# A change to a kernel

A Trainium2 kernel in Tile. Each change is traced through the code before it is run; then its result is given, and at the end why.

## The inputs

From the reference program:

~~~python
D_MODEL = 2048
BATCH = 1
SEQ = 256
DEPTH = 1
GRID_W = 64
MIX_W = D_MODEL
RWKV_W = MIX_W // 2
ATTN_W = MIX_W - RWKV_W
HEAD_DIM = 64
RWKV_HEADS = RWKV_W // HEAD_DIM
ATTN_Q_HEADS = ATTN_W // HEAD_DIM
ATTN_KV_HEADS = 4
KV_GROUPS = ATTN_Q_HEADS // ATTN_KV_HEADS
KV_W = ATTN_KV_HEADS * HEAD_DIM
DECAY_LORA = 96
AAA_LORA = 96
GATE_LORA = 256
GN_EPS = 64e-5
ROPE_THETA = 10000.0
ROPE_AXIS_DIM = HEAD_DIM // 2
Q_BLOCK = 128
NORM_EPS = 1e-6
PEER_HEADS = 8
PEER_KEY_DIM = 256
PEER_HALF = PEER_KEY_DIM // 2
N_KEYS = 128
N_EXPERTS = N_KEYS * N_KEYS
PEER_TOPK = 16
PEER_CHUNK = 128
RWKV_SPLITS = (RWKV_W, 2 * RWKV_W, 3 * RWKV_W,
               3 * RWKV_W + DECAY_LORA, 3 * RWKV_W + 2 * DECAY_LORA,
               3 * RWKV_W + 2 * DECAY_LORA + AAA_LORA, 3 * RWKV_W + 2 * DECAY_LORA + 2 * AAA_LORA)
RWKV_COLS = 3 * RWKV_W + 2 * DECAY_LORA + 2 * AAA_LORA + GATE_LORA
IN_SPLITS = (RWKV_COLS, RWKV_COLS + ATTN_W, RWKV_COLS + ATTN_W + KV_W)
def setup_inputs(seed: int = 0) -> dict:
    key = jax.random.key(seed)
    ks = jax.random.split(key, 32)
    L, D, C = DEPTH, D_MODEL, RWKV_W
    nrm = lambda k, shape, scale: jax.random.normal(k, shape, jnp.float32) * scale
    return {
        "x": nrm(ks[0], (BATCH, SEQ, D), 1.0),
        "w_in": nrm(ks[1], (L, D, IN_COLS), D ** -0.5),
        "mu_prev": jax.random.uniform(ks[2], (L, RWKV_COLS), jnp.float32, 0.0, 0.5),
        "mu_next": jax.random.uniform(ks[3], (L, RWKV_COLS), jnp.float32, 0.0, 0.5),
        "w0": jax.random.uniform(ks[4], (L, 2, C), jnp.float32, -6.0, -1.0),
        "w2": nrm(ks[5], (L, 2, DECAY_LORA, C), 0.5 * DECAY_LORA ** -0.5),
        "a0": nrm(ks[6], (L, 2, C), 0.1),
        "a2": nrm(ks[7], (L, 2, AAA_LORA, C), AAA_LORA ** -0.5),
        "g2": nrm(ks[8], (L, GATE_LORA, C), GATE_LORA ** -0.5),
        "k_k": 0.85 + nrm(ks[9], (L, C), 0.05),
        "k_a": 1.0 + nrm(ks[10], (L, C), 0.05),
        "r_k": nrm(ks[11], (L, RWKV_HEADS, HEAD_DIM), 0.1),
        "lnx_w": 1.0 + nrm(ks[12], (L, C), 0.02),
        "lnx_b": nrm(ks[13], (L, C), 0.01),
        "q_norm_w": 1.0 + nrm(ks[14], (L, HEAD_DIM), 0.02),
        "k_norm_w": 1.0 + nrm(ks[15], (L, HEAD_DIM), 0.02),
        "w_out": nrm(ks[16], (L, MIX_W, D), MIX_W ** -0.5),
        "norm1_w": 1.0 + nrm(ks[17], (L, D), 0.02),
        "norm2_w": 1.0 + nrm(ks[18], (L, D), 0.02),
        "w_pq": nrm(ks[19], (L, D, PEER_HEADS * PEER_KEY_DIM), D ** -0.5),
        "sub_keys": nrm(ks[20], (L, PEER_HEADS, 2, N_KEYS, PEER_HALF), PEER_HALF ** -0.5),
        "u_tab": nrm(ks[21], (L, N_EXPERTS, D), D ** -0.5),
        "v_tab": nrm(ks[22], (L, N_EXPERTS, D), 0.1),
        "normf_w": 1.0 + nrm(ks[23], (D,), 0.02),
    }
def setup_inputs(seed=0):
    import zlib
    import numpy as np
    out = dict(_drawn_inputs(seed))
    spreads = {}
    factors = {'w2': 5.91,
     'a0': 3.881,
     'k_k': 13.094,
     'k_a': 2.672,
     'lnx_w': 32.976,
     'lnx_b': 59.427,
     'q_norm_w': 8.0,
     'k_norm_w': 8.0,
     'norm1_w': 3.825,
     'norm2_w': 34.085,
     'normf_w': 8.29}
    for name, (base, spread) in spreads.items():
        noise = np.random.default_rng([zlib.crc32(name.encode()), seed]).standard_normal(out[name].shape)
        drawn = base * np.exp(spread * noise) if base else spread * noise
        out[name] = __import__('jax').numpy.asarray(drawn.astype(out[name].dtype))
    for name, factor in factors.items():
        out[name] = (out[name] * factor).astype(out[name].dtype)
    return out
~~~

## The kernel

This version passes the check below. Parts that the changes do not touch are left out, as marked.

~~~python
import math
import numpy as np
import concourse.bass as bass
import concourse.tile as tile
from concourse import mybir
F = mybir.dt.float32
R = mybir.dt.float32r
BF = mybir.dt.bfloat16
U32 = mybir.dt.uint32
I32 = mybir.dt.int32
AF = mybir.ActivationFunctionType
OP = mybir.AluOpType
AX = mybir.AxisListType
PSUM = bass.MemoryType.PSUM
DRAM = bass.MemoryType.DRAM
PRM = {}
_o = 0
for _n, _w in (("mp", 30), ("mn", 30), ("w0", 16), ("a0", 16), ("kk", 8), ("ka", 8), ("rk", 8),
               ("lw", 8), ("lb", 8), ("qn", 1), ("kn", 1), ("n1", 16), ("n2", 16)):
    PRM[_n] = (_o, _w)
    _o += _w
NPRM = _o
CST = {}
_o = 0
for _n, _w in (("ident", 128), ("ones", 128), ("bones", 128), ("ml", 64), ("mr", 64),
               ("md", 32), ("h01", 2), ("carry", 256), ("iota", 128)):
    CST[_n] = (_o, _w)
    _o += _w
NCST = _o
RAWB = 4
NSB = 26
AHEAD = 3
ROUTE = 21
IRATE = (3, 4)
STEP = 2000
EXPC = float(np.exp(-0.5))
def constants():
    c = np.zeros((128, NCST), np.float32)
    def put(n, v):
        o, w = CST[n]
        c[:, o:o + w] = v.reshape(128, w)
    p = np.arange(128)
    h, l = p // 64, p % 64
    j = np.arange(64)
    put("ident", np.eye(128))
    put("ones", np.ones((128, 128)))
    put("bones", (h[:, None] == h[None]).astype(float))
    put("ml", (l[:, None] < j[None]).astype(float))
    put("mr", (l[:, None] <= j[None]).astype(float))
    put("md", -(l[:, None] % 32 < np.arange(32)[None]).astype(float))
    put("h01", np.stack([l < 32, l >= 32], 1).astype(float))
    put("carry", np.tile((np.arange(256) % 64 != 0).astype(float), (128, 1)))
    rot = np.zeros((128, 128))
    for q in range(128):
        b = q % 32
        if b < 16:
            rot[q + 16, q] = -1.0
        else:
            rot[q - 16, q] = 1.0
    swp = np.zeros((128, 128))
    swp[p, (p + 64) % 128] = 1.0
    t = np.arange(256)
    inv = (np.float32(10000.0) ** (-np.arange(0, 32, 2, dtype=np.float32) / np.float32(32))).astype(np.float32)
    ang = np.zeros((128, 256), np.float32)
    for q in range(128):
        pos = (t // 64 if (q % 64) < 32 else t % 64).astype(np.float32)
        ang[q] = pos * inv[q % 16]
    put("iota", np.tile(np.arange(128.0), (128, 1)))
    return c, np.concatenate([rot, swp, np.cos(ang), np.sin(ang)], 1).astype(np.float32)
def layout(i):
# ... lines 71 to 84 left out
    def put(n, v):
        a, wd = PRM[n]
        prm[:v.shape[0], a:a + wd] = v
# ... lines 88 to 99 left out
    put("qn", np.tile(f("q_norm_w")[0], 2)[:, None])
    put("kn", np.tile(f("k_norm_w")[0], 2)[:, None])
# ... lines 102 to 106 left out
    o["l2"] = np.ascontiguousarray(l2.transpose(2, 1, 0, 3))
    o["g2"] = np.ascontiguousarray(f("g2")[0].reshape(2, 128, 4, 256).transpose(2, 1, 0, 3))
    o["wout"] = np.ascontiguousarray(f("w_out")[0].reshape(16, 128, 16, 128).transpose(2, 1, 0, 3))
    o["wpq"] = np.ascontiguousarray(f("w_pq")[0].reshape(16, 128, 16, 128).transpose(2, 1, 0, 3))
# ... lines 111 to 115 left out
class Counted:
    def __init__(self, engine):
        self.engine, self.n = engine, 0
    def __getattr__(self, name):
        f = getattr(self.engine, name)
        def run(*args, **kw):
            size = lambda x: math.prod(x.shape[1:]) if hasattr(x, "shape") else 0
            self.n += 60 + max(map(size, args[:2]))
            return f(*args, **kw)
        return run
def body(tc, a, out, dbg={}):
    nc = tc.nc
    V, S, G, T = Counted(nc.vector), nc.scalar, nc.gpsimd, nc.tensor
    open_pools = []
    def pool(name, bufs=1, space=None, side=None):
        kw = {k: v for k, v in (("space", space), ("side", side)) if v is not None}
        if space is None or space == PSUM:
            kw["reuse_waits"] = "tile"
        c = tc.tile_pool(name=name, bufs=bufs, **kw)
        p = c.__enter__()
        open_pools.append((p, c))
        return p
    def close(*ps_):
        for q in ps_:
            i = [x[0] for x in open_pools].index(q)
            open_pools.pop(i)[1].__exit__(None, None, None)
    def tap(name, t):
        if name in dbg:
            nc.sync.dma_start(dbg[name], t)
    def mm(o, l, r, start=True, stop=True):
        T.matmul(o, l, r, start=start, stop=stop, skip_group_check=True)
    def act(o, i, f=AF.Copy, **kw):
        S.activation(o, i, f, **kw)
    def tt(e, o, x, y, op):
        e.tensor_tensor(o, x, y, op=op)
    const = pool("const")
    cst = const.tile([128, NCST], F)
    prm = const.tile([128, NPRM], F)
    nc.sync.dma_start(prm, a["prm"])
    C = lambda n: cst[:, CST[n][0]:CST[n][0] + CST[n][1]]
    Pm = lambda n, j=0, w=1: prm[:, PRM[n][0] + j:PRM[n][0] + j + w]
    ident, ones, bones = C("ident"), C("ones"), C("bones")
    der = const.tile([128, 30 + 16 + 16 + 8 + 8], F)
# ... lines 159 to 170 left out
    rstdb = const.tile([128, 256], F)
    xtp = pool("xtp", side="right")
    def hole(k, shape, dt=F):
        return (xtp if k < 4 else ldp).tile(shape, dt, name=f"h{k}")
    yp = pool("yp", side="right")
    sgl = yp.tile([128, 2, 256], F)
    def mm3(ps, sH, sL, mH, mL, start, stop):
        mm(ps, sH, mH, start, False)
        mm(ps, sH, mL, False, False)
        mm(ps, sL, mH, False, stop)
    def rsqrt(pool_, o, x, n, scale, add, guard=None):
        w = pool_.tile([128, 4, n], F, name=f"rs{n}")
# ... lines 183 to 187 left out
        for it in range(3):
            tt(V, q, y, y, OP.mult)
            tt(V, q, q, h, OP.mult)
            V.scalar_tensor_tensor(o if it == 2 else y, q, 1.5, y, op0=OP.add, op1=OP.mult)
        if guard is not None:
            V.tensor_scalar(o, o, guard, None, op0=OP.min)
    def spread(p, s):
        for b in range(2):
            T.transpose(p[:, b * 128:(b + 1) * 128], s[:, b], ident)
    pp = pool("pp", 2, PSUM)
    ps = pool("ps", 1, PSUM)
    NB = {"pr": 2, "pt": 1, "pc": 3}
    def bank(tag="pr"):
        return ps.tile([128, 512], F, name=tag, bufs=NB[tag])
    def pj(w=256):
        return pp.tile([128, w], F, name="pj")
    two = lambda p: p.rearrange("p (a b) -> p a b", a=2)
    stp = pool("st2")
    todo, raws, hl = [], {}, {}
    at_ = {"load": 0, "split": 0, "use": 0}
    def load_piece():
        i = at_["load"]
        raws[i] = stp.tile([128, 8, 128], F, name="raw", bufs=RAWB)
        todo[i][0](raws[i])
        at_["load"] += 1
    def split_piece():
        i = at_["split"]
        raw = raws.pop(i)
        H = stp.tile([128, 8, 128], R, name="wH", bufs=AHEAD + 1)
        L = stp.tile([128, 8, 128], R, name="wL", bufs=AHEAD + 1)
        act(H, raw)
        tt(todo[i][2], L, raw, H.bitcast(F), OP.subtract)
        hl[i] = (H, L)
        at_["split"] += 1
    def go():
        i = at_["use"]
        while at_["load"] < min(len(todo), i + AHEAD + RAWB):
            if at_["load"] >= at_["split"] + RAWB:
                split_piece()
            load_piece()
        while at_["split"] < min(len(todo), i + AHEAD + 1):
            split_piece()
        todo[i][1](*hl.pop(i))
        at_["use"] += 1
    def from_rows(src):
        return lambda raw: nc.sync.dma_start(raw, src)
    tasks = []
    def step():
        V.n = 0
        for t in list(tasks):
            tasks.remove(t)
            if next(t, StopIteration) is not StopIteration:
                tasks.append(t)
            if V.n >= STEP:
                break
    xp, done, zs, sgl_, tl_ = {}, set(), {}, [], []
    def x_block(n, c, evict):
        def use(H, L):
            if c == 0:
                xp[n] = bank()[:, :256] if n == 24 else pj()
            for k in range(8):
                mm3(xp[n], H[:, k], L[:, k], xS[:, c + k, 0], xS[:, c + k, 1], c + k == 0, c + k == 15)
            if c:
                tasks.append(evict(n, xp.pop(n)))
        return from_rows(a["win"][n, :, c:c + 8, :]), use, V
    def shift(n, p, zs):
        z = pools.get("at2", wk).tile([128, 256], F, name="z", bufs=2)
        tt(V, z, p, rstdb, OP.mult)
        act(zs, z, AF.Identity, scale=c0[:, n:n + 1])
        yield
        V.scalar_tensor_tensor(zs[:, 1:], z[:, :-1], Pm("mp", n), zs[:, 1:], op0=OP.mult, op1=OP.add)
        V.scalar_tensor_tensor(zs[:, :-1], z[:, 1:], Pm("mn", n), zs[:, :-1], op0=OP.mult, op1=OP.add)
    def ev_lora(n, p):
        if n == 24:
            tl_.append(wk.tile([128, 4, 256], F, name="tl"))
        t = tl_[0][:, n - 24] if n < 28 else sgl[:, n - 28]
        yield from shift(n, p, t)
        yield
        if n < 26:
            act(t, t, AF.Tanh)
        if n == 27:
            done.add("tl")
        elif n > 27:
            act(t, t, AF.Tanh, scale=0.5)
            G.tensor_scalar(t, t, 0.5, 0.5, op0=OP.mult, op1=OP.add)
            done.add(n)
    def ev_unit(n, p):
        nm, u, i = "rkv"[n // 8], n % 8 // 2, n % 2
        if i == 0:
            zs[nm, u] = wk.tile([128, 2, 256], F, name="z" + nm, bufs=2)
        yield from shift(n, p, zs[nm, u][:, i])
        done.add((n,))
    def ev_attn(n, p):
        g = (n - 30) // 2
        if g not in zA:
            zA[g] = (at if g in (0, 4) else pools["at2"]).tile([128, 2, 256], F, name=f"zA{g}")
        tt(V, zA[g][:, n % 2], p, rstdb, OP.mult)
        done.add((n,))
        yield
    pv2, vA, zA, pools = [], [], {}, {}
    def v_piece(c):
        def use(H, L):
            if c == 0:
                pv2.extend(pj() for _ in range(2))
                vA.append(at.tile([128, 2, 256], F, name="vA"))
            H, L = (t.rearrange("p (a b) n -> p a (b n)", b=2) for t in (H, L))
            for k in range(4):
                kk_ = 4 * c + k
                for b in range(2):
                    s = slice(b * 128, (b + 1) * 128)
                    mm3(pv2[b], xS[:, kk_, 0, s], xS[:, kk_, 1, s], H[:, k], L[:, k], kk_ == 0, kk_ == 15)
            if c == 3:
                for b in range(2):
                    act(vA[0][:, b], pv2[b], AF.Identity, scale=rstd[:, b])
                done.add("V")
        return (lambda raw: nc.sync.dma_start(raw.rearrange("p (a b) n -> p a (b n)", b=2),
                                              a["wv"][:, 4 * c:4 * c + 4, :])), use, V
    def out_attn(n):
        def use(H, L):
            p = pj()
            for k in range(8):
                mm3(p, H[:, k], L[:, k], yS[0][:, 8 + k, 0], yS[0][:, 8 + k, 1], k == 0, k == 7)
            tasks.append(add_out([(n, p)]))
        return from_rows(a["wout"][n, :, 8:16, :]), use, V
    def add_out(ps_):
        for n, p in ps_:
            tt(V, x2(n), p, x2(n), OP.add)
        yield
    def two_rows(m, c):
        def load(raw):
            nc.sync.dma_start(raw.rearrange("p (n k) m -> p n k m", n=2),
                              a["wout"][2 * m:2 * m + 2, :, c:c + 4, :].rearrange("n p k m -> p n k m"))
        return load
    def out_scan(m):
        def use(H, L):
            o = []
            for i in range(2):
                p = pj()
                for k in range(4):
                    mm3(p, H[:, 4 * i + k], L[:, 4 * i + k], yS[0][:, k, 0], yS[0][:, k, 1], k == 0, k == 3)
                o.append((2 * m + i, p))
            tasks.append(add_out(o))
        return two_rows(m, 0), use, V
    sqs = {}
    def square_sum(n):
        for b in range(2):
            mm(pss[:, b:b + 1], sqs[n][:, b * 128:(b + 1) * 128], ones[:, 0:1], n + b == 3, n == 15)
    def late(m):
        def use(H, L):
            for i in range(2):
                n = 2 * m + i
                p = bank()[:, :256] if n % 2 else pj()
                for k in range(4):
                    mm3(p, H[:, 4 * i + k], L[:, 4 * i + k], yS[0][:, 4 + k, 0], yS[0][:, 4 + k, 1], k == 0, k == 3)
                if n:
                    rest(n - 1)
                tt(V, x2(n), p, x2(n), OP.add)
                act(hh[:, n, 0], x2(n), AF.Copy, scale=Pm("n2", n))
                if n % 4 == 0:
                    sq[0] = s2p.tile([128, 4, 256], F, name="sq", bufs=2)
                act(sq[0][:, n % 4], x2(n), AF.Square)
        return two_rows(m, 4), use, V
    def rest(n):
        V.scalar_tensor_tensor(hh[:, n, 1], x2(n), Pm("n2", n), hh[:, n, 0].bitcast(F), op0=OP.mult, op1=OP.subtract)
        if n % 4 == 3:
            sqs[n] = s2p.tile([128, 256], F, name="sm", bufs=2)
            V.tensor_reduce(sqs[n], sq[0].rearrange("p k t -> p t k"), axis=AX.X, op=OP.add)
    sq = [None]
    LOW = -3.4e38
    qs, qp = {}, {}
    def wide(p, H, L, c):
        for k in range(8):
            mm(p, H[:, k], hh[:, c + k].rearrange("p x t -> p (x t)"), c + k == 0, False)
            mm(p[:, 0:256], L[:, k], hh[:, c + k, 0], False, c + k == 15)
    def query(n, c):
        def use(H, L):
            if c == 0:
                qp[n] = bank() if n % 2 else pj(512)
            wide(qp[n], H, L, c)
            if c:
                p = qp.pop(n)
                qs[n] = s2p.tile([128, 256], F, name="q", bufs=3)
                act(qs[n], p[:, 256:512])
                tt(V, qs[n], p[:, 0:256], qs[n], OP.add)
        return from_rows(a["wpq"][n, :, c:c + 8, :]), use, G
    def top16(vo, io, x, w):
        V.max(vo[:, 0:8], x)
        V.max_index(io[:, 0:8], vo[:, 0:8], x)
        V.match_replace(w, vo[:, 0:8], x, LOW)
        V.max(vo[:, 8:16], w)
        V.max_index(io[:, 8:16], vo[:, 8:16], w)
    scs = {}
    def scores_of(n):
        p = bank("pc").rearrange("p (a b) -> p a b", b=128)
        for b in range(2):
            mm(p[:, b], qs[n][:, b * 128:(b + 1) * 128], skT[:, n])
        scs[n] = skp.tile([128, 2, 128], F, name="sc", bufs=2)
        for b in range(2):
            act(scs[n][:, b], p[:, b], AF.Copy, scale=rstd2[:, b])
    def search(n, b):
        w = skp.tile([128, 128], F, name="mr", bufs=2)
        top16(val[:, b, n], idx[:, b, n], scs[n][:, b], w)
    SX, sp = [], []
    Sb, upp = {}, {}
    def up(i, j, c, eng):
        def use(H, L):
            if c == 0:
                upp[i, j] = bank() if j else pj(512)
            p = upp[i, j]
            wide(p, H, L, c)
            if c:
                if not j:
                    Sb[i] = SX[0][:, i % NSB] if i % NSB < 16 else sp[0].tile([128, 2, 256], F, name="S")
                act(Sb[i][:, j], p[:, 256:512])
                tt(V, Sb[i][:, j], p[:, 0:256], Sb[i][:, j], OP.add)
        return from_rows(a["u"][2 * i + j, :, c:c + 8, :]), use, eng
    pd = {}
    def down(g, dc, e0, eng):
        last = g == 15 and dc == 3
        def part(b, e0, H, L):
            aH, aL = aHL[g]
            t = slice(b * 128, (b + 1) * 128)
            for e in range(2):
                mm3(pd[0][b], aH[:, e0 + e, t], aL[:, e0 + e, t], H[:, e], L[:, e], e0 + e == 0, e0 + e == 7)
        def use(H, L):
            H, L = (t.rearrange("p (e a) b -> p e (a b)", e=2) for t in (H, L))
            if e0 == 0:
                pd[0] = [bank("pc") for _ in range(2)]
            if last and e0 == 4:
                pd[1] = H, L
                return
            for b in range(2):
                if last and e0 == 6:
                    part(b, 4, *pd[1])
                part(b, e0, H, L)
                if e0 == 6:
                    o = acc[:, b, dc * 512:(dc + 1) * 512]
                    tt(V, o, pd[0][b], o, OP.add)
                    if g == 15:
                        finish(b, dc, o)
        return from_rows(a["v"][g, dc, :, e0:e0 + 2].rearrange("p e (a b) -> p (e a) b", a=4)), use, eng
    blocks = [(8, ev_unit), (9, ev_unit)] + [(n, ev_lora) for n in range(24, 28)]
    for u in range(4):
        blocks += [(b + 2 * u + i, ev_unit) for b in (8, 0, 16)[u == 0:] for i in range(2)]
    blocks += [(n, ev_attn) for n in (38, 39, 30, 31)]
    todo += [x_block(n, c, ev) for n, ev in blocks for c in (0, 8)]
    todo += [v_piece(c) for c in range(4)]
    NQ = len(todo)
    todo += [x_block(n, c, ev_attn) for n in range(32, 38) for c in (0, 8)]
    todo += [x_block(n, c, ev_lora) for n in (28, 29) for c in (0, 8)]
    NX = len(todo)
    todo += [out_attn(n) for n in range(16)]
    NA = len(todo)
    todo += [out_scan(m) for m in range(8)]
    NO = len(todo)
    todo += [late(m) for m in range(8)]
    todo += [query(n, c) for n in range(16) for c in (0, 8)]
    ups = [(i, j, c) for i in range(64) for j in range(2) for c in (0, 8)]
    eng_of = lambda: V if len(todo) % 3 == 0 else G
    for r, (i, j, c) in enumerate(ups[:4 * NSB]):
        todo.append(up(i, j, c, V if 9 <= r < ROUTE + 68 else G))
    for g in range(16):
        for dc in range(4):
            for e0 in range(0, 8, 2):
                todo.append(down(g, dc, e0, eng_of()))
        for x in ups[4 * NSB + 16 * g:4 * NSB + 16 * g + 16]:
            todo.append(up(*x, eng_of()))
    order = tc.manual_schedule(engines={mybir.EngineType.PE, mybir.EngineType.Activation, mybir.EngineType.DVE,
                                        mybir.EngineType.Pool, mybir.EngineType.SP})
    order.__enter__()
    xS = actp.tile([128, 16, 2, 256], R, name="xy")
    yB = pool("yB")
    yb = yB.tile([128, 8, 256], F, name="yb")
    pro = pool("pro", side="right")
    xrs = [pro.tile([128, 4, 256], F, name=f"xr{c}") for c in range(4)]
    def tokens(c):
        for k in range(4):
            n = 4 * c + k
            act(xS[:, n, 0], xrs[c][:, k], AF.Copy, scale=Pm("n1", n))
            V.scalar_tensor_tensor(xS[:, n, 1], xrs[c][:, k], Pm("n1", n), xS[:, n, 0].bitcast(F),
                                   op0=OP.mult, op1=OP.subtract)
    def squares(c):
        sq = pro.tile([128, 4, 256], F, name="xq", bufs=2)
        act(sq, xrs[c], AF.Square)
        sm = pro.tile([128, 256], F, name="xs", bufs=4)
        V.tensor_reduce(sm, sq.rearrange("p k t -> p t k"), axis=AX.X, op=OP.add)
        return sm
    nc.sync.dma_start(xrs[0], a["xT"][:, 0:4, :])
    load_piece()
    for c in range(1, 4):
# ... lines 478 to 487 left out
    rstd = const.tile([128, 2, 1], F)
    dr = pool("dr", 1, DRAM)
    wk = pool("wk", 1)
# ... lines 491 to 509 left out
    at = pool("at", side="right")
    go()
    step()
    def headsum(pl, sq, s1, scale, add, guard=None, bt="pr"):
        p = bank(bt)[:, :8].rearrange("p (b i h) -> p b i h", b=2, i=2)
        for b in range(2):
            for i in range(2):
                mm(p[:, b, i], sq[:, i, b * 128:(b + 1) * 128], bones[:, 0:128:64], b + i == 0, True)
        rsqrt(pl, s1, p.rearrange("p b i h -> p (b i h)"), 8, scale, add, guard)
    def headspread(s2, s1, bt="pr"):
        p = two(bank(bt))
        for i in range(2):
            for b in range(2):
                T.transpose(p[:, i, b * 128:(b + 1) * 128],
                            s2[:, 4 * b + 2 * i:4 * b + 2 * i + 2].rearrange("p h n -> p (h n)"), ident)
        return p
    def widen(pl, s1, name, bufs=1):
        s2 = pl.tile([128, 8, 64], F, name=name, bufs=bufs)
        act(s2, s1[:, :, None].to_broadcast([128, 8, 64]))
        return s2
    D2 = [dr.tile([4, 128, 4, 8, 64], F, name=f"D{u}") for u in range(4)]
    DV = [dr.tile([4, 128, 4, 64], F, name=f"V{u}") for u in range(4)]
    own = [slice(0, 64), slice(64, 128)]
    oth = own[::-1]
    Ptp = [wk.tile([128, 4, 65], F, name=f"Pt{i}") for i in range(2)]
    for i in range(2):
        V.memset(Ptp[i][:, :, 0:1], 1.0)
    def rev(t, d):
        return t[:, ::-1] if d else t
    c4 = lambda t: t.rearrange("p (c n) -> p c n", n=64)
    bc4 = lambda n, s: C(n)[s, None, :].to_broadcast([C(n)[s].shape[0], 4, C(n).shape[1]])
    ALL = slice(0, 128)
    tri, pcs, kks, ksums, los = {}, {}, {}, {}, {}
    def heads_of(u):
        if u % 2 == 0:
            k = u // 2
            tri[k] = (ldp.tile([128, 32, 32], F, name="L21", bufs=2), ldp.tile([128, 32, 32], F, name="Ld"))
            pcs[k] = ldp.tile([128, 2, 4, 4], F, name="Pc", bufs=2)
        zk = zs["k", u]
        kk = kks[u] = wk.tile([128, 2, 256], F, name="kk", bufs=2)
        kq = ksums[u] = wk.tile([128, 2, 256], F, name="ks", bufs=2)
# ... lines 551 to 554 left out
        s1 = wk.tile([128, 8], F, name="s1")
        headsum(wk, kq, s1, 1.0, 0.0, 1e12)
        yield
        s2 = kq.rearrange("p i t -> p (i t)").rearrange("p (g n) -> p g n", n=64)
# ... lines 559 to 562 left out
    def all_heads():
        for u in range(4):
            while not ((9 + 2 * u,) in done and (u < 2 or ("P", u - 2) in done)):
                yield
            yield from heads_of(u)
            yield
    def operands(u, i, d):
# ... lines 570 to 572 left out
        tile_ = lambda shape, n: wk.tile(shape, F, name=f"{n}{i}")
# ... lines 574 to 602 left out
        AK = tile_([128, 4, 3, 64], "AK")
# ... lines 604 to 652 left out
        D = D2[u][:, :, ch].rearrange("c p x n -> p c x n")
# ... lines 654 to 659 left out
    def operand_tasks():
        last = {}
        for u in range(4):
            while not (("head", u) in done and "tl" in done):
                yield
            for d in range(2):
                los[u, d] = wk.tile([96, 2, 256], F, name=f"lo{d}")
# ... lines 667 to 711 left out
    def merge(k):
        L21 = tri[k][0]
        T1, T2 = inv[k]
        for j, u in enumerate((2 * k, 2 * k + 1)):
            TT = hole(2, [128, 16, 64])
# ... lines 717 to 738 left out
            for ch in range(4):
                nc.sync.dma_start(D2[u][:, :, ch, 7].rearrange("c p n -> p c n"), TT[:, 4 * ch:4 * ch + 4])
            yield
        done.add(("M", k))
    def inverses():
        for k in range(2):
            while fin.get(2 * k + 1, 0) < 4:
                yield
            rate = IRATE[k]
            for n, _ in enumerate(inverse(k)):
                if n % rate == rate - 1:
                    yield
            yield
            yield from merge(k)
    rope = at.tile([128, 768], F, name="rope")
    nc.sync.dma_start(rope, a["rope"])
    RP = {"rot": rope[:, 0:128], "swp": rope[:, 128:256], "cos": rope[:, 256:512], "sin": rope[:, 512:768]}
    kW = at.tile([128, 2, 256], F, name="kW")
    c2 = lambda n: RP[n][:, None, :].to_broadcast([128, 2, 256])
    def qk_block(n, w):
        z = zA[n]
        q = at.tile([128, 2, 256], F, name="aq")
# ... lines 761 to 763 left out
        s1 = at.tile([128, 8], F, name="s1")
        headsum(at, q, s1, 1.0 / 64, 1e-6)
        yield
        s2 = widen(at, s1, "aq")
        yield
        tt(V, z, z, headspread(s2, s1), OP.mult)
        yield
        p = bank()
        mm(p, RP["rot"], z)
        q = at.tile([128, 2, 256], F, name="aq")
# ... lines 774 to 778 left out
    def all_qk():
        while not {(38,), (39,)} <= done:
            yield
        yield from qk_block(4, Pm("kn"))
        p = bank()
        mm(p, RP["swp"], zA[4])
        act(kW, two(p))
        yield
        for g in range(4):
            while not {(30 + 2 * g,), (31 + 2 * g,)} <= done:
                yield
            yield from qk_block(g, Pm("qn"))
            done.add(("qk", g))
    pes, pts, sms_, pys = {}, {}, {}, {}
    def scores(e):
        at2 = pools["at2"]
        g, hq = divmod(e, 4)
        i, h = divmod(hq, 2)
        s = slice(64 * h, 64 * h + 64)
        kt = (zA[4] if g % 2 == h else kW)[s, g // 2]
        if hq == 0:
            sms_[g] = at2.tile([128, 2, 4], F, name="sm", bufs=2)
# ... lines 801 to 803 left out
        mx = at2.tile([128, 2], F, name="mx", bufs=2)
        V.tensor_reduce(mx, p, axis=AX.X, op=OP.max)
        V.tensor_scalar(mx, mx, -0.125, None, op0=OP.mult)
        pes[e] = at2.tile([128, 2, 256], F, name="pe", bufs=2)
# ... lines 808 to 810 left out
    def turned(e):
        p = two(bank())
        pe = pes.pop(e)
        for sb in range(2):
            for b in range(2):
                T.transpose(p[:, sb, b * 128:(b + 1) * 128], pe[:, b, sb * 128:(sb + 1) * 128], ident)
        pts[e] = pools["at2"].tile([128, 2, 256], F, name="pt", bufs=2)
        act(pts[e], p)
    def values(e):
        g, hq = divmod(e, 4)
        if hq == 0:
            pys[g] = bank("pt").rearrange("p (b a n) -> p b a n", a=4, n=64)
        py, pt = pys[g], pts.pop(e)
        for b in range(2):
            for sb in range(2):
                mm(py[:, b, hq], pt[:, sb, b * 128:(b + 1) * 128], vA[0][:, sb, g * 64:(g + 1) * 64],
                   sb == 0, sb == 1)
        if hq == 3:
            yA[g] = zA[g].rearrange("p b (a n) -> p b a n", n=64)
            V.reciprocal(sms_[g], sms_[g])
            tt(V, yA[g], py, sms_[g][:, :, :, None].to_broadcast([128, 2, 4, 64]), OP.mult)
    yA = {}
    def attend():
        while not ("at2" in pools and "V" in done and ("qk", 0) in done):
            yield
        for e in range(18):
# ... lines 837 to 841 left out
            if e < 16:
                while ("qk", g) not in done:
                    yield
                scores(e)
            yield
    def attended():
        for g in range(4):
            while not (g in yA and yS):
                yield
            y = yA[g].rearrange("p b a n -> p b (a n)")
# ... lines 852 to 856 left out
            act(yS[0][:, s, 0], p)
            tt(V, yS[0][:, s, 1], p, yS[0][:, s, 0].bitcast(F), OP.subtract)
            yield
        done.add("A")
    QD = nc.scalar
    heads8 = [(j, ch, h) for j in range(2) for ch in range(4) for h in range(2)]
    p8 = lambda: bank("pc").rearrange("p (j c n) -> p j c n", j=2, c=4)
    def chunk_load(us, c):
        PK = [pools["ck"].tile([128, 4, 8, 64], F, name="PK", bufs=4) for _ in us]
        VV = pools["ck"].tile([128, 2, 4, 2, 64], F, name="VV", bufs=2)
        for j, u in enumerate(us):
            QD.dma_start(PK[j], D2[u][c])
            for h in range(2):
                QD.dma_start(VV[oth[h], j, :, h], DV[u][(c + h) % 4, oth[h]])
        return PK, VV
    first = {}
    def chain(k):
        us, Pc = (2 * k, 2 * k + 1), pcs[k]
        rwc = pools["rwc"]
        heads = heads8
        y = ldp.tile([128, 32, 32], F, name="L21", bufs=2)
        y = y.rearrange("p (j i a) b -> p j i (a b)", j=2, i=2).rearrange("p j i (c n) -> p j i c n", n=64)
        N = None
        nxt = first.pop(k) if k in first else chunk_load(us, 0)
        yield
        for c in range(4):
            PK, VV = nxt
            if c < 3:
                nxt = chunk_load(us, c + 1)
            elif k == 0 and ("M", 1) in done:
                first[1] = chunk_load((2, 3), 0)
            pX = p8()
            for j, ch, h in heads:
                r = ALL if c else oth[h]
                mm(pX[own[h], j, ch], PK[j][r, ch, h], VV[r, j, ch, h])
            X = rwc.tile([128, 2, 4, 64], F, name="X")
            act(X, pX)
            yield
            pY = p8()
            if c:
                for j, ch, h in heads:
                    mm(pY[own[h], j, ch], N[own[h], j, ch], PK[j][own[h], ch, 6], j + ch == 0, False)
            pU = p8()
            for j, ch, h in heads:
# ... lines 901 to 904 left out
            if c < 3:
# ... lines 906 to 908 left out
                N2 = rwc.tile([128, 2, 4, 64], F, name="N", bufs=2)
                pcb = Pc[:, :, :, c:c + 1].to_broadcast([128, 2, 4, 64])
                if c:
                    tt(V, N2, pN, N, OP.add)
                tt(V, N2, N2 if c else pN, pcb, OP.mult)
                N = N2
                for h in range(2):
                    V.tensor_copy(nxt[1][own[h], :, :, h], N[own[h]])
            for j, ch, h in heads:
                mm(pY[own[h], j, ch], VV[:, j, ch, h], PK[j][:, ch, 2 + h], not c, True)
            yf, yw = y[:, :, :, c], y[:, :, :, 3 - c, ::-1]
            if c < 2:
                act(yf, pY[:, :, 0:2])
                act(yw, pY[:, :, 2:4])
            else:
                tt(V, yf, pY[:, :, 0:2], yf, OP.add)
                tt(V, yw, pY[:, :, 2:4], yw, OP.add)
            yield
        es = [epilogue(u, y[:, j].rearrange("p a c n -> p a (c n)")) for j, u in enumerate(us)]
        for _ in es[0]:
            next(es[1], None)
            yield
        for _ in es[1]:
            pass
        done.add(("C", k))
    def epilogue(u, y):
        rwc = pools["rwc"]
        j_ = u % 2
        g2 = rwc.tile([128, 2, 256], F, name=f"g2{j_}")
        nc.sync.dma_start(g2, a["g2"][u])
        p = bank("pc")
        mm(p, bones, y)
        V.scalar_tensor_tensor(y, two(p), -1.0 / 64, y, op0=OP.mult, op1=OP.add)
        q = rwc.tile([128, 2, 256], F, name="N", bufs=2)
        act(q, y, AF.Square)
        yield
        s1 = rwc.tile([128, 8], F, name=f"s1{j_}")
        headsum(rwc, q, s1, 1.0 / 64, 64e-5, bt="pc")
        s2 = widen(rwc, s1, "N", 2)
        yield
        tt(V, y, y, headspread(s2, s1, bt="pc"), OP.mult)
        for i in range(2):
            j = 2 * u + i
            act(y[:, i], y[:, i], AF.Identity, scale=Pm("lw", j), bias=Pm("lb", j))
        while not (yS and {28, 29} <= done):
            yield
        p = bank("pc")
        for i in range(2):
            for k in range(2):
                mm(p[:, i * 256:(i + 1) * 256], g2[:, k, i * 128:(i + 1) * 128], sgl[:, k], k == 0, k == 1)
        gt = rwc.tile([128, 2, 256], F, name=f"g2{j_}")
        act(gt, two(p))
        yield
        tt(V, y, y, yb[:, 2 * u:2 * u + 2], OP.add)
        tt(V, y, y, gt, OP.mult)
        s = slice(2 * u, 2 * u + 2)
        act(yS[0][:, s, 0], y)
        tt(V, yS[0][:, s, 1], y, yS[0][:, s, 0].bitcast(F), OP.subtract)
    def chains():
        for k in range(2):
            while not (("M", k) in done and "ck" in pools):
                yield
            yield from chain(k)
    x2T = []
    x2 = lambda n: x2T[n // 4][:, n % 4]
    yS = []
    def reorder():
        while ("P", 3) not in done:
            yield
        close(wk)
        pools["at2"] = pool("at2", side="right")
        pools["rwc"] = pool("rwc", 1)
        pools["ck"] = pool("ck")
        while ("M", 1) not in done:
            yield
        for k in range(4):
            x2T.append(hole(k, [128, 4, 256]))
            nc.sync.dma_start(x2T[k], a["xT"][:, 4 * k:4 * k + 4])
    tasks += [all_heads(), operand_tasks(), bonuses(), inverses(), reorder(), all_qk(), attend(), attended(), chains()]
    slots = 0
    while at_["use"] < NO or ("C", 1) not in done:
        i = at_["use"]
        ok = i < NO
        if i == NX and not yS:
            yS.append(actp.tile([128, 16, 2, 256], R, name="xy"))
        if NX <= i < NA:
            ok = "A" in done and bool(x2T)
        elif NA <= i < NO:
            ok = ("C", 0) in done
        for u in range(2, 4):
            if 8 + 12 * u < i < NX and ("P", u - 2) not in done:
                ok = False
        if NQ < i < NX and "at2" not in pools:
            ok = False
        slots += 1
        if "at2" in pools and i < NX and slots % 2:
            ok = False
        if ok:
            go()
        step()
    close(pools["ck"], pools["rwc"], pools["at2"], at, ldp, yB)
    close(yp)
    accp = pool("accp", side="right")
    hhp = pool("hhp", side="right")
    hh = hhp.tile([128, 16, 2, 256], R, name="hh")
    tk = pool("tk", side="right")
    skp = pool("skp", side="right")
    s2p = pool("s2p", side="right")
    pss = bank("pc")
    skT = skp.tile([128, 16, 128], F, name="skT")
    val = tk.tile([128, 2, 16, 16], F, name="val")
    idx = tk.tile([128, 2, 16, 16], U32, name="idx")
    for m in range(8):
        go()
        if m in (4, 6):
            square_sum(2 * m - 5)
    nc.sync.dma_start(skT, a["sk"])
    rstd2 = const.tile([128, 2, 1], F)
    rb2 = const.tile([128, 256], F, name="rstdb")
    cds, heads = {}, []
    best = tk.tile([128, 2, 8, 16], F, name="best")
    bix = tk.tile([128, 2, 8, 16], U32, name="bix")
    def sums(h, b):
        v, w = val[:, b, 2 * h], val[:, b, 2 * h + 1]
        cd = cds[h, b] = tk.tile([128, 80], F, name="cd", bufs=3)
        act(cd[:, 0:16], w, AF.Identity, bias=v[:, 0:1])
        for i in range(1, 8):
            act(cd[:, 8 + 8 * i:16 + 8 * i], w[:, 0:8], AF.Identity, bias=v[:, i:i + 1])
        act(cd[:, 72:80], v[:, 8:16], AF.Identity, bias=w[:, 0:1])
    def second():
        for h, b in list(cds):
            w = tk.tile([128, 80], F, name="mr2", bufs=2)
            top16(best[:, b, h], bix[:, b, h], cds.pop((h, b)), w)
        if heads:
            sums(*heads.pop(0))
    def find(n, b):
        search(n, b)
        if n % 2:
            heads.append((n // 2, b))
    for n in range(16):
        go()
        second()
        if n == 0:
            rest(15)
            square_sum(11)
        if n > 2:
            find(n - 3, 1)
        go()
        second()
        if n == 0:
            square_sum(15)
            rsqrt(s2p, rstd2[:, :, 0], pss[:, 0:2], 2, 1.0 / 2048, 1e-6)
        if n == 2:
            psb = bank("pc")[:, :256]
            spread(psb, rstd2.to_broadcast([128, 2, 128]))
            act(rb2, psb)
        if n > 1:
            scores_of(n - 2)
            find(n - 2, 0)
    hk = accp.tile([128, 3, 256], F, name="hk")
    ees = [tk.tile([128, 3, 128], F, name="ee", bufs=2) for _ in range(2)]
    acc = accp.tile([128, 2, 2048], F, name="acc")
    SX.append(actp.tile([128, 16, 2, 256], F, name="xy"))
    def turn(b, c):
        p = bank("pc")
        for j in range(4):
            T.transpose(p[:, j * 128:(j + 1) * 128], x2T[c][:, j, b * 128:(b + 1) * 128], ident)
        act(acc[:, b, c * 512:(c + 1) * 512], p)
    def route(b):
        gt = ees[b][:, 2].rearrange("p (h k) -> p h k", h=8)
        tt(V, gt, best[:, b], best[:, b, :, 0:1].to_broadcast([128, 8, 16]), OP.subtract)
        act(gt, gt, AF.Exp)
        yield
        gs = tk.tile([128, 8], F, name="gs")
        V.tensor_reduce(gs, gt, axis=AX.X, op=OP.add)
        V.reciprocal(gs, gs)
        tt(V, gt, gt, gs[:, :, None].to_broadcast([128, 8, 16]), OP.mult)
        yield
        bx = bix[:, b].rearrange("p h k -> p (h k)")
        row, col = (tk.tile([128, 128], U32, name=n) for n in ("row", "col"))
        V.tensor_scalar(row, bx, 3, None, op0=OP.logical_shift_right)
        V.tensor_scalar(col, bx, 7, None, op0=OP.bitwise_and)
        mx, i0, g8 = (tk.tile([128, 128], F, name=n) for n in ("mx", "i0", "g8"))
# ... lines 1092 to 1096 left out
        ix = [tk.tile([128, 8, 16], BF, name=f"ix{x}") for x in range(2)]
        flat = lambda t: t.rearrange("p h k -> p (h k)")
        tt(V, flat(ix[0]), i0, mx, OP.add)
        tt(V, g8, g8, mx, OP.subtract)
        yield
        tt(V, flat(ix[1]), col, g8, OP.add)
        ee = ees[b]
        yield
        for x in range(2):
            oh = tk.tile([128, 8, 16, 16], BF, name="oh", bufs=2)
            tt(V, oh, ix[x][:, :, None, :].to_broadcast([128, 8, 16, 16]),
               rows[:, None].to_broadcast([128, 8, 16, 16]), OP.is_equal)
            yield
            tt(V, oh, oh, exs[b, x], OP.mult)
# ... lines 1111 to 1116 left out
    def numbers(b, x):
        exs[b, x] = tk.tile([128, 8, 16, 16], BF, name="ex", bufs=2)
        act(exs[b, x], idx[:, b].rearrange("p (h x) k -> p h x k", x=2)[:, :, x, :, None].to_broadcast([128, 8, 16, 16]))
    def route_end(b):
        p = bank("pc").rearrange("p (a b) -> p a b", b=128)
        for x in range(3):
            T.transpose(p[:, x], ees[b][:, x], ident)
        act(hk[:, :, b * 128:(b + 1) * 128], p[:, 0:3])
    rows = tk.tile([128, 16, 16], BF, name="rows")
    act(rows, C("iota")[:, 0:16, None].to_broadcast([128, 16, 16]))
    shift = tk.tile([128, 3], F, name="shift")
    for i, v in enumerate((-72.0, -1.0, 8.0)):
        G.memset(shift[:, i:i + 1], v)
    def both():
        for b in range(2):
            yield from route(b)
    parts = both()
    for r in range(ROUTE):
        go()
        second()
        if r == 0:
            find(13, 1)
            scores_of(14)
        elif r < 3:
            find(14, r - 1)
            if r == 1:
                scores_of(15)
        elif r < 5:
            find(15, r - 3)
        elif r < 7:
            numbers(0, r - 5)
        else:
            for _ in range(1 + (r % 2 or r > 15)):
                next(parts, 0)
            if r in (12, 14):
                numbers(1, r // 2 - 6)
        if r > 4 and r % 2 == 0:
            turn((r - 6) // 8, (r - 6) % 8 // 2)
        if r == 15:
# ... lines 1156 to 1166 left out
    gd = gdr.tile([16, 128, 128, 16], F, name="gd")
    oo, gcs = {}, {}
    def hot(x):
        o1 = gp.tile([128, 4, 128], F, name="o1", bufs=3)
        o2 = gp.tile([128, 4, 128], F, name="o2", bufs=3)
        tt(V, o1, C("iota")[:, None, :].to_broadcast([128, 4, 128]),
           hk[:, 0, 4 * x:4 * x + 4, None].to_broadcast([128, 4, 128]), OP.is_equal)
        for j in range(4):
            V.tensor_scalar(o2[:, j], C("iota"), hk[:, 1, 4 * x + j:4 * x + j + 1], hk[:, 2, 4 * x + j:4 * x + j + 1],
                            op0=OP.is_equal, op1=OP.mult)
        oo[x] = o1, o2
    def gate(x):
        c, q = divmod(x, 4)
        if q == 0:
            gcs[c] = gp.tile([128, 128, 16], F, name="gc", bufs=2)
        o1, o2 = oo.pop(x)
        p = bank("pc").rearrange("p (a b) -> p a b", b=128)
        for j in range(4):
            mm(p[:, j], o1[:, j], o2[:, j])
        act(gcs[c][:, :, 4 * q:4 * q + 4].rearrange("p e t -> p t e"), p)
        if q == 3:
            nc.sync.dma_start(gd[c], gcs.pop(c))
# ... lines 1189 to 1198 left out
    ss = fp.tile([128, 2, 4], F, name="ss")
    nfb = []
    gs, aHL = {}, {}
    def finish(b, c, o):
        fq = sp[0].tile([128, 512], F, name="S")
# ... lines 1204 to 1207 left out
        fo = sp[0].tile([128, 512], F, name="S")
        tt(V, fo, o, nfb[c], OP.mult)
        rf = fp.tile([128, 1], F, name=f"rf{b}")
# ... lines 1211 to 1216 left out
    def gate_load(g):
        gs[g] = [hole(2 * (g % 2) + k, [128, 8, 8, 16]) for k in range(2)]
        for k in range(2):
            nc.sync.dma_start(gs[g][k], gd[8 * k:8 * k + 8, :, 8 * g:8 * g + 8, :].rearrange("c p e t -> p c e t"))
    def norm(g, q):
        tt(V, Sb[4 * g + q], Sb[4 * g + q], rb2[:, None].to_broadcast([128, 2, 256]), OP.mult)
    def gelu(g, q):
        act(Sb[4 * g + q], Sb[4 * g + q], AF.Gelu)
    def weigh(g, q):
        s = Sb[4 * g + q]
        for k in range(2):
            sv = s[:, :, k * 128:(k + 1) * 128].rearrange("p j (c t) -> p j c t", t=16)
            tt(V, sv, sv, gs[g][k][:, :, 2 * q:2 * q + 2].rearrange("p c j t -> p j c t"), OP.mult)
    def round_(g, q):
        if q == 0:
            aHL[g] = [ep.tile([128, 8, 256], R, name=n, bufs=2) for n in ("aH", "aL")]
        act(aHL[g][0][:, 2 * q:2 * q + 2], Sb[4 * g + q])
    def remain(g, q):
        aH, aL = aHL[g]
        tt(V, aL[:, 2 * q:2 * q + 2], Sb.pop(4 * g + q), aH[:, 2 * q:2 * q + 2].bitcast(F), OP.subtract)
# ... lines 1237 to 1269 left out
    for g in range(16):
        nxt = ready(g + 1) if g < 15 else iter(())
# ... lines 1272 to 1283 left out
        if g == 10:
            for c in range(4):
                nfb.append(sp[0].tile([128, 512], F, name="S"))
# ... lines 1287 to 1290 left out
def kernel(**inputs):
    import concourse.bacc as bacc
    from concourse.bass_utils import run_bass_kernel_spmd
    arrays = layout(inputs)
    nc = bacc.Bacc("TRN2", target_bir_lowering=False, num_devices=1)
    aps = {n: nc.dram_tensor(n, v.shape, mybir.dt.from_np(v.dtype), kind="ExternalInput").ap()
           for n, v in arrays.items()}
    out = nc.dram_tensor("out", (256, 2048), F, kind="ExternalOutput").ap()
    with tile.TileContext(nc, schedule_with_timeline_sim=True) as tc:
        body(tc, aps, out)
    r = run_bass_kernel_spmd(nc, [arrays], core_ids=[0])
    return r.results[0]["out"].reshape(1, 256, 2048)
~~~

## The check

Each version is built for the chip and then run in the instruction-level simulator with its race detector on. The run must end, and the outputs must be finite and agree with the reference within bounds. A version can fail by a data race, a semaphore race, a deadlock, NaN or inf, wrong values, a read of memory that it has not written, or a refusal by the build. The simulator fills memory that was never written with NaN and refuses most reads of bytes that still belong to an earlier tile. Tile gives a tile its slot at its first write; tiles of one tag take their slots in the order in which the code first writes them, while other ready work may be reordered; a deadlock over slots is found when the kernel is built. The race detector takes semaphore waits and drains, with what follows from them, as order. Queue order serves between TensorE's matmuls and transposes, except in the row-tile case below; on another engine it does not order a compute instruction's write after an earlier compute instruction's read, whatever the distance. It also counts as data races, when nothing orders them, two engines on one PSUM bank and 32-partition quadrant, reads included; two matmuls from different row tiles of one tiling mode into one bank and quadrant; and two Pool instructions in which different Q7 cores both read or both write the same 16 partitions, the cores being counted from each operand's start partition. A wait on an engine's compute instruction covers its earlier compute instructions. Most reads of SBUF or PSUM bytes last written under another tensor's name are refused, padding included.

## Change 1, to the kernel above

~~~diff
--- before.py
+++ after.py
@@ -32,7 +32,7 @@
 AHEAD = 3
 ROUTE = 21
 IRATE = (3, 4)
-STEP = 2000
+STEP = 9999
 EXPC = float(np.exp(-0.5))
 def constants():
     c = np.zeros((128, NCST), np.float32)
@@ -204,42 +204,58 @@
     two = lambda p: p.rearrange("p (a b) -> p a b", a=2)
     stp = pool("st2")
     todo, raws, hl = [], {}, {}
-    at_ = {"load": 0, "split": 0, "use": 0}
+    at_ = {"load": 0, "split": 0, "rest": 0, "use": 0}
     def load_piece():
         i = at_["load"]
         raws[i] = stp.tile([128, 8, 128], F, name="raw", bufs=RAWB)
         todo[i][0](raws[i])
         at_["load"] += 1
-    def split_piece():
+    def round_piece():
         i = at_["split"]
-        raw = raws.pop(i)
         H = stp.tile([128, 8, 128], R, name="wH", bufs=AHEAD + 1)
         L = stp.tile([128, 8, 128], R, name="wL", bufs=AHEAD + 1)
-        act(H, raw)
-        tt(todo[i][2], L, raw, H.bitcast(F), OP.subtract)
+        act(H, raws[i])
         hl[i] = (H, L)
         at_["split"] += 1
-    def go():
+    def rest_pieces():
+        while at_["rest"] < at_["split"]:
+            i = at_["rest"]
+            H, L = hl[i]
+            tt(todo[i][2], L, raws.pop(i), H.bitcast(F), OP.subtract)
+            at_["rest"] += 1
+    def split_piece():
+        round_piece()
+        rest_pieces()
+    def go(late=False):
         i = at_["use"]
         while at_["load"] < min(len(todo), i + AHEAD + RAWB):
             if at_["load"] >= at_["split"] + RAWB:
                 split_piece()
             load_piece()
         while at_["split"] < min(len(todo), i + AHEAD + 1):
-            split_piece()
+            round_piece()
+        if not late:
+            rest_pieces()
         todo[i][1](*hl.pop(i))
         at_["use"] += 1
     def from_rows(src):
         return lambda raw: nc.sync.dma_start(raw, src)
-    tasks = []
-    def step():
+    tasks, ends = [], []
+    def step(late=False):
+        now = list(ends)
+        ends.clear()
         V.n = 0
+        for t in now:
+            next(t)
+        if late:
+            go(True)
         for t in list(tasks):
             tasks.remove(t)
             if next(t, StopIteration) is not StopIteration:
                 tasks.append(t)
             if V.n >= STEP:
                 break
+        tasks[:0] = now
     xp, done, zs, sgl_, tl_ = {}, set(), {}, [], []
     def x_block(n, c, evict):
         def use(H, L):
@@ -248,10 +264,10 @@
             for k in range(8):
                 mm3(xp[n], H[:, k], L[:, k], xS[:, c + k, 0], xS[:, c + k, 1], c + k == 0, c + k == 15)
             if c:
-                tasks.append(evict(n, xp.pop(n)))
+                ends.append(evict(n, xp.pop(n)))
         return from_rows(a["win"][n, :, c:c + 8, :]), use, V
     def shift(n, p, zs):
-        z = pools.get("at2", wk).tile([128, 256], F, name="z", bufs=2)
+        z = pools.get("at2", wk).tile([128, 256], F, name="z", bufs=3)
         tt(V, z, p, rstdb, OP.mult)
         act(zs, z, AF.Identity, scale=c0[:, n:n + 1])
         yield
@@ -307,7 +323,7 @@
             p = pj()
             for k in range(8):
                 mm3(p, H[:, k], L[:, k], yS[0][:, 8 + k, 0], yS[0][:, 8 + k, 1], k == 0, k == 7)
-            tasks.append(add_out([(n, p)]))
+            ends.append(add_out([(n, p)]))
         return from_rows(a["wout"][n, :, 8:16, :]), use, V
     def add_out(ps_):
         for n, p in ps_:
@@ -322,11 +338,11 @@
         def use(H, L):
             o = []
             for i in range(2):
-                p = pj()
+                p = bank()[:, :256] if i else pj()
                 for k in range(4):
                     mm3(p, H[:, 4 * i + k], L[:, 4 * i + k], yS[0][:, k, 0], yS[0][:, k, 1], k == 0, k == 3)
                 o.append((2 * m + i, p))
-            tasks.append(add_out(o))
+            ends.append(add_out(o))
         return two_rows(m, 0), use, V
     sqs = {}
     def square_sum(n):
@@ -869,7 +885,6 @@
             for h in range(2):
                 QD.dma_start(VV[oth[h], j, :, h], DV[u][(c + h) % 4, oth[h]])
         return PK, VV
-    first = {}
     def chain(k):
         us, Pc = (2 * k, 2 * k + 1), pcs[k]
         rwc = pools["rwc"]
@@ -877,14 +892,12 @@
         y = ldp.tile([128, 32, 32], F, name="L21", bufs=2)
         y = y.rearrange("p (j i a) b -> p j i (a b)", j=2, i=2).rearrange("p j i (c n) -> p j i c n", n=64)
         N = None
-        nxt = first.pop(k) if k in first else chunk_load(us, 0)
+        nxt = chunk_load(us, 0)
         yield
         for c in range(4):
             PK, VV = nxt
             if c < 3:
                 nxt = chunk_load(us, c + 1)
-            elif k == 0 and ("M", 1) in done:
-                first[1] = chunk_load((2, 3), 0)
             pX = p8()
             for j, ch, h in heads:
                 r = ALL if c else oth[h]
@@ -924,7 +937,11 @@
                 tt(V, yf, pY[:, :, 0:2], yf, OP.add)
                 tt(V, yw, pY[:, :, 2:4], yw, OP.add)
             yield
+        yield from close_chain(k, us, y)
+    def close_chain(k, us, y):
         es = [epilogue(u, y[:, j].rearrange("p a c n -> p a (c n)")) for j, u in enumerate(us)]
+        while k and ("C", 0) not in done:
+            yield
         for _ in es[0]:
             next(es[1], None)
             yield
@@ -934,22 +951,25 @@
     def epilogue(u, y):
         rwc = pools["rwc"]
         j_ = u % 2
-        g2 = rwc.tile([128, 2, 256], F, name=f"g2{j_}")
-        nc.sync.dma_start(g2, a["g2"][u])
         p = bank("pc")
         mm(p, bones, y)
         V.scalar_tensor_tensor(y, two(p), -1.0 / 64, y, op0=OP.mult, op1=OP.add)
-        q = rwc.tile([128, 2, 256], F, name="N", bufs=2)
+        q = rwc.tile([128, 2, 256], F, name=f"g2{j_}")
         act(q, y, AF.Square)
         yield
         s1 = rwc.tile([128, 8], F, name=f"s1{j_}")
         headsum(rwc, q, s1, 1.0 / 64, 64e-5, bt="pc")
-        s2 = widen(rwc, s1, "N", 2)
+        s2 = q.rearrange("p i t -> p (i t)").rearrange("p (g n) -> p g n", n=64)
+        act(s2, s1[:, :, None].to_broadcast([128, 8, 64]))
         yield
         tt(V, y, y, headspread(s2, s1, bt="pc"), OP.mult)
         for i in range(2):
             j = 2 * u + i
             act(y[:, i], y[:, i], AF.Identity, scale=Pm("lw", j), bias=Pm("lb", j))
+        g2 = rwc.tile([128, 2, 256], F, name=f"g2{j_}")
+        nc.sync.dma_start(g2, a["g2"][u])
+        yield
+        yield
         while not (yS and {28, 29} <= done):
             yield
         p = bank("pc")
@@ -1003,9 +1023,9 @@
         slots += 1
         if "at2" in pools and i < NX and slots % 2:
             ok = False
-        if ok:
-            go()
-        step()
+        step(ok)
+        rest_pieces()
+    step()
     close(pools["ck"], pools["rwc"], pools["at2"], at, ldp, yB)
     close(yp)
     accp = pool("accp", side="right")
~~~

### Trace

1. The hunks in order.
 - `STEP` goes from 2000 to 9999: more generators advance per `step`.
 - `split_piece` is cut into `round_piece` (H by ScalarE) and `rest_pieces` (L by `todo[i][2]`), on tags `raw`, `wH`, `wL`, four slots each.
 - `go(late)` may defer L. `step(late)` runs new evictions (`ends`) first, then `go(True)`, then `tasks`.
 - `x_block`, `out_attn` and `out_scan` append to `ends`; `z` gets 3 slots; `out_scan` puts its second output in tag `pr`.
 - `first` (early load of chain 1) is removed; `close_chain` is split off.
 - `epilogue` takes `q` and `s2` from tag `g2{j_}` instead of `N`, and loads `g2` later, with two more yields.
 - The main loop calls `step(ok)` and `rest_pieces()`, with a closing `step()`.

2. Is L of piece i written before `todo[i][1](*hl.pop(i))` when the go is late? The non-late `go()` before the loop leaves split = rest = i+3 for the next i. A late go at i loads piece i+6, rounds piece i+3, and uses piece i, whose L was written at least one trip earlier. The loop's `rest_pieces()` then writes L of i+3. Later, non-late goes call `rest_pieces()` before the use. Every L precedes its matmuls.

3. Do the slots cycle? At a late go, unsplit raws are i+3, i+4 and i+5; loading i+6 takes the slot of i+2. Its readers, `act(H, raws[i])` and the subtract, were both issued in the previous trip. H of i+3 takes the slot of i-1, used in the previous go. L of i+3 is first written after the use of i, with only i+1 and i+2 necessarily live. The catch-up branch `if at_["load"] >= at_["split"] + RAWB` calls `split_piece`, which rounds one piece and rests everything pending. With the engines in written order, no slot waits for a later instruction.

4. Can `next(t)` without a default raise StopIteration? `ev_lora` and `ev_unit` yield inside `shift`; `ev_attn` ends with `yield`; `add_out` yields after its loop. Each reaches one yield, and each has finished reading its PSUM tile by then: `tt(V, z, p, rstdb...)`, the `zA` multiply, or every add of `add_out`.

5. PSUM slots of `pj`, two of them. Block n ends in step k; step k+1 evicts it before its go. Block n+1 takes the other slot meanwhile. The v pieces take two `pj` at once: block 31 ends in step k, and in k+1 its eviction precedes `pv2.extend`, so both are free. `out_attn` uses one per trip, evicted at the next step's head. `out_scan` uses one `pj` and one `pr` per trip; at that stage `"A"` is in `done`, and chain 1's printed epilogue passes `bt="pc"`, so `pr` is not contested. The closing `step()` evicts a last `out_scan` before `late(0)` reuses either tag.

6. Block 24 holds a `pr` slot. Is it held too long now? The slot is taken because blocks 8 and 9 occupy both `pj` before the first `step()`; the exact placement of the early goes is left out. If go 4 is the one before that step, step A evicts 8 and 9, the next `go()` finishes 24, and step B evicts 24 at its head. In step B block 9 finishes; `all_heads` joins `tasks` only after it, and its `headsum` takes a `pr` slot and reads it in the same turn. `headspread` comes after a further yield, likewise after 24's eviction. No cycle there.

7. Slots of `z`. A shift's first half runs in step k and its second half in that step's successor, after any new first half at that step's head. Two are alive at once in steady state. If the early goes leave 8, 9 and 24 in `ends` together, three are alive, matching `bufs=3`; a fourth would need a further block finished, which takes two more goes, and the second halves come first. The growth is 1 KiB per partition in `wk` and in `at2`; the totals cannot be formed from the printed lines.

8. Could `reorder` close `wk` with a `z` still alive? Shifts before NQ are units and LoRA blocks 24 to 27; `("P", 3)` appears to need them, though `operand_tasks` is partly left out. Blocks 28 and 29 have i > NQ, and `NQ < i < NX and "at2" not in pools` blocks them until `at2` exists.

9. Does the later `done` timing hurt? Unit tiles `zk`, `zr` and `zv` have two slots; the guard `8 + 12 * u < i` still holds goes at 33 and 45 until `("P", u-2)`, and the eviction that makes the tile comes later still. The waits in the left-out parts of `operand_tasks` are not visible; every unit block still publishes `done.add((n,))` after its last write. 29 becomes done a few steps after NX; the loop keeps stepping meanwhile. `yS` is made at i == NX, after the last read of `xS`.

10. The epilogue, tag `g2{j_}`, one slot. `q` is written by Square and read by `headsum`'s matmuls; `s2` is a view of the same tile, [128, 8, 64] from 512 columns, overwritten after those reads (Tile tracks it within the tile). `headspread` reads it, and then the `g2` DMA takes the slot after the transposes. `gt` takes it after the gate matmuls. All readers precede the next first write. `q` in chain 1 follows the last read of `gt` in chain 0. Tag `N` has fewer users, its size unchanged.

11. Lockstep: es[1] advances once per turn of es[0]. When es[0] ends, es[1] is already past `while not (yS and {28, 29} <= done)`, because it tested the same state in the same turn, so draining it cannot spin. `while k and ("C", 0) not in done` is false at once, as `chains` runs sequentially. A gate DMA on SP now waits for TensorE transposes that are already issued.

12. Removing `first`: chain 1 loads its chunk 0 itself after `("M", 1)`, the wait that `chains` already has. PK has four slots, two per chunk; chain 0's last chunks were read earlier. The D2 read still follows merge's DMA writes through the tracked DRAM tile. The other halves of VV are written in `chain`, partly left out and not altered there.

13. PSUM conflicts: each of the eight banks (`pj` 2, `pr` 2, `pt` 1, `pc` 3) is one live tile at a time, so the collision between two engines that the Trainium skill's PSUM page describes needs an unsynchronised pair, which Tile orders per tile. No operand moves to GpSimd with PSUM.

14. Weighing: no certain fault appears. Residual risks are the extra KiB of `z` and step-count assumptions in unprinted generators. The riskiest new access is the deferred L, closed by `rest_pieces()` after each `step(ok)`; next is `s2` on top of `q`, closed by the reads in `headsum` preceding it. The forecast is a pass.

Verdict before the run: it passes the check (chance of passing: 77 in 100).

### Result

The version passed the check. It also gave the right result on a Trainium2 chip.

## Why change 1 passed

A near version deadlocked:

~~~text
DeadlockException: Deadlock detected!
Tile z_410 (needed by I-411, InstTensorTensor from kernel.py::124) is waiting for a slot of tag 'z' (without tag= or offset=, a tile's tag is its name) of pool 'wk' (bufs=2); all of that tag's slots are held by z_366, z_369.
Tile raw_473 (needed by I-474, InstDMACopy from kernel.py::242) is waiting for a slot of tag 'raw' (without tag= or offset=, a tile's tag is its name) of pool 'st2' (bufs=4); all of that tag's slots are held by raw_277, raw_330, raw_379, raw_432.
If the tiles on a line above must be live at the same time, raise bufs= for their tag or give some of them another tag.
[cut]
~~~

From that version to this one (the hunks that bear on the fault; 9 others are left out):

~~~diff
--- before.py
+++ after.py
@@ -245,13 +245,10 @@
         now = list(ends)
         ends.clear()
-        if late:
-            go(True)
         V.n = 0
         for t in now:
             next(t)
-        tasks.extend(now)
+        if late:
+            go(True)
         for t in list(tasks):
-            if t in now:
-                continue
             tasks.remove(t)
             if next(t, StopIteration) is not StopIteration:
@@ -259,4 +256,5 @@
             if V.n >= STEP:
                 break
+        tasks[:0] = now
     xp, done, zs, sgl_, tl_ = {}, set(), {}, [], []
     def x_block(n, c, evict):
@@ -270,5 +268,5 @@
         return from_rows(a["win"][n, :, c:c + 8, :]), use, V
     def shift(n, p, zs):
-        z = pools.get("at2", wk).tile([128, 256], F, name="z", bufs=2)
+        z = pools.get("at2", wk).tile([128, 256], F, name="z", bufs=3)
         tt(V, z, p, rstdb, OP.mult)
         act(zs, z, AF.Identity, scale=c0[:, n:n + 1])
~~~

The easiest place to break was the `z` tag. A `shift` writes `z` in its first half, and after a `yield` its second half still reads it, so an eviction whose second half has not run keeps a slot.

In the near version `bufs=2` was set, and `step` ran `go(True)`, then `next(t)` for all of `now`, then the older tasks. A new first half could therefore write a third `z` before the older second halves had been issued. With the engines under `manual_schedule`, that write waits for reads that stand behind it on the same engine. The message shows this: `z_410`, needed by an `InstTensorTensor`, waits while `z_366` and `z_369` hold both slots. The `raw` line, four slots full before `raw_473`, is likely a consequence: the subtract that frees a `raw` would stand behind the blocked instruction on VectorE.

In this version `z` has `bufs=3`, and `tasks[:0] = now` puts the evictions at the head of the list, so their second halves come first in the next task round, ahead of any `STEP` cut. New first halves still precede older second halves, so the third slot is what admits them. The rule comes from the message and the code. Which of the two lines alone would suffice is not run.

The trace in hindsight. The forecast was right. Step 7 decided it: three `z` live if early blocks gather, against `bufs=3`. It did not credit `tasks[:0] = now`, which keeps second halves at the front.

Step 4 stands: the `z` multiply that reads the PSUM tile precedes the first `yield`. Step 7 is false in "Two are alive at once in steady state": in the main loop a step makes at most one go and a block takes two, so the second half of one `shift` is issued before the next first half, and one `z` is live there. The error is on the safe side.

Steps 6 and 7 rested on left-out early goes; steps 8, 9 and 12 on left-out parts of `operand_tasks` and `chain`. The pass settles the doubts about the `z` growth, the `pr` slot of block 24 and the `g2{j_}` reuse for this build.

To carry over. When a change reorders generators that hold a pool tile across a `yield` under a manual schedule, count the live tiles of that tag at each new first write, and, where they already fill `bufs`, check that the instructions releasing one of them are issued before it.
